# A change to a kernel

A Trainium2 kernel in raw Bass. Each change is traced through the code before it is run; then its result is given, and at the end why.

## The inputs

From the reference program:

~~~python
D_MODEL = 1024
BATCH = 1
SEQ = 256
DEPTH = 2
HEAD_DIM = 64
N_HEADS_A = 8
N_HEADS_B = 8
MOBA_BLOCK = 256
MOBA_TOPK = 3
MOBA_QCHUNK = 32
DILATED_PAIRS = ((128, 1), (512, 4), (2048, 16))
BAND_BLOCK = 128
ROPE_THETA = 10000.0
GDN_QK_HEADS = 8
GDN_V_HEADS = 16
GDN_HEAD_DIM = 128
GDN_CONV = 4
GDN_CHUNK = 64
N_EXPERTS = 32
N_GROUPS = 4
EXPERTS_PER_GROUP = N_EXPERTS // N_GROUPS
TOP_K = 2
D_FF_EXPERT = 512
MOE_BLOCK = 256
LN_EPS = 1e-5
NORM_EPS = 1e-6
NEG = -1e30
N_EVEN = (DEPTH + 1) // 2
N_ODD = DEPTH // 2
AB_HEADS = N_HEADS_A + N_HEADS_B
AB_IN = 3 * AB_HEADS * HEAD_DIM
AB_OUT = AB_HEADS * HEAD_DIM
GDN_QK = GDN_QK_HEADS * GDN_HEAD_DIM
GDN_V = GDN_V_HEADS * GDN_HEAD_DIM
GDN_CONV_CH = 2 * GDN_QK + GDN_V
GDN_IN = GDN_CONV_CH + GDN_V + 2 * GDN_V_HEADS
DEEPNORM_ALPHA = (2.0 * DEPTH) ** 0.25
DEEPNORM_BETA = (8.0 * DEPTH) ** -0.25
kernel_name = "moba_dilated_gdn_grouped_moe_deepnorm"
f32 = jnp.float32
_drawn_inputs = setup_inputs
def setup_inputs(seed: int = 0) -> dict:
    key = jax.random.key(seed)
    ks = jax.random.split(key, 20)
    def nrm(k, shape, scale):
        return jax.random.normal(k, shape, f32) * scale
    beta = DEEPNORM_BETA
    dt = jnp.exp(jax.random.uniform(ks[6], (N_ODD, GDN_V_HEADS), f32, math.log(1e-3), math.log(1e-1)))
    return {
        "x": nrm(ks[0], (BATCH, SEQ, D_MODEL), 1.0),
        "ab_w_in": nrm(ks[1], (N_EVEN, D_MODEL, AB_IN), D_MODEL ** -0.5),
        "ab_w_out": nrm(ks[2], (N_EVEN, AB_OUT, D_MODEL), beta * AB_OUT ** -0.5),
        "gdn_w_in": nrm(ks[3], (N_ODD, D_MODEL, GDN_IN), D_MODEL ** -0.5),
        "gdn_conv_w": nrm(ks[4], (N_ODD, GDN_CONV, GDN_CONV_CH), GDN_CONV ** -0.5),
        "gdn_a_log": jnp.log(jax.random.uniform(ks[5], (N_ODD, GDN_V_HEADS), f32, 1.0, 16.0)),
        "gdn_dt_bias": dt + jnp.log(-jnp.expm1(-dt)),
        "gdn_norm_g": 1.0 + nrm(ks[7], (N_ODD, GDN_HEAD_DIM), 0.02),
        "gdn_w_out": nrm(ks[8], (N_ODD, GDN_V, D_MODEL), beta * GDN_V ** -0.5),
        "mix_ln_g": 1.0 + nrm(ks[9], (DEPTH, D_MODEL), 0.02),
        "mix_ln_b": nrm(ks[10], (DEPTH, D_MODEL), 0.02),
        "router_w": nrm(ks[11], (D_MODEL, N_EXPERTS), D_MODEL ** -0.5),
        "router_bias": nrm(ks[12], (N_EXPERTS,), 0.01),
        "moe_w1": nrm(ks[13], (DEPTH, N_EXPERTS, D_MODEL, D_FF_EXPERT), D_MODEL ** -0.5),
        "moe_w3": nrm(ks[14], (DEPTH, N_EXPERTS, D_MODEL, D_FF_EXPERT), D_MODEL ** -0.5),
        "moe_w2": nrm(ks[15], (DEPTH, N_EXPERTS, D_FF_EXPERT, D_MODEL), beta * D_FF_EXPERT ** -0.5),
        "ffn_ln_g": 1.0 + nrm(ks[16], (DEPTH, D_MODEL), 0.02),
        "ffn_ln_b": nrm(ks[17], (DEPTH, D_MODEL), 0.02),
    }
def setup_inputs(seed=0):
    import zlib
    import numpy as np
    out = dict(_drawn_inputs(seed))
    spreads = {}
    factors = {'gdn_norm_g': 8.0}
    for name, (base, spread) in spreads.items():
        noise = np.random.default_rng([zlib.crc32(name.encode()), seed]).standard_normal(out[name].shape)
        drawn = base * np.exp(spread * noise) if base else spread * noise
        out[name] = __import__('jax').numpy.asarray(drawn.astype(out[name].dtype))
    for name, factor in factors.items():
        out[name] = (out[name] * factor).astype(out[name].dtype)
    return out
~~~

## The kernel

This version passes the check below. Parts that the changes do not touch are left out, as marked.

~~~python
from contextlib import ExitStack
import numpy as np
import concourse.bass as bass
from concourse import mybir
F32 = mybir.dt.float32
BF16 = mybir.dt.bfloat16
I32 = mybir.dt.int32
U32 = mybir.dt.uint32
U8 = mybir.dt.uint8
ALU = mybir.AluOpType
ACT = mybir.ActivationFunctionType
AX = mybir.AxisListType.X
P = 128
D = 1024
SEQ = 256
NT = SEQ // P
DJ = D // P
HALF = 512
# ... lines 19 to 26 left out
VH = 16
# ... lines 28 to 38 left out
GDN_COLS = (2, 3, 0, 1, 4, 5, 6, 7, 8, 9, 10, 11)
# ... lines 40 to 43 left out
TILES = P // CAP
Q = D // TILES
FH = HALF // TILES
# ... lines 47 to 104 left out
for _n, _w in (("ident", P), ("ones", P), ("upper", P), ("mask_a", 384), ("mask_b", 384), ("cos", 64), ("sin", 64),
# ... lines 106 to 108 left out
N_CONST = _at
def tables():
# ... lines 111 to 115 left out
    put("ident", p == np.arange(P)[None])
# ... lines 117 to 132 left out
class Own:
    def __init__(self, eng, sem):
        self.eng, self.sem, self.n, self.loop = eng, sem, 0, None
    def __call__(self, ins):
        ins.then_inc(self.sem, 1)
        self.n += 1
    def wait(self):
        self.eng.wait_ge(self.sem, self.n if self.loop is None else self.loop + self.n)
# ... lines 141 to 143 left out
def build(nc, a, out):
    with ExitStack() as ctx:
        def sb(name, shape, dt=F32):
            return ctx.enter_context(nc.sbuf_tensor(name, shape, dt))
        def sem(name):
            return ctx.enter_context(nc.semaphore(name))
        ring = sb("ring", [P, RING, DJ, HALF])
# ... lines 151 to 154 left out
        held = sb("held", [P, DJ, HALF])
        arena = sb("arena", [P, 72 * 256])
        const = sb("const", [P, N_CONST])
# ... lines 158 to 169 left out
        psum = [ctx.enter_context(nc.psum_tensor(f"bank{i}", [P, HALF], F32)) for i in range(8)]
        def k(name):
            at, w = COLS[name]
            return const[:, at:at + w]
        ident = k("ident")
# ... lines 175 to 188 left out
        qk_tok = area(32, [NT, HALF])
        rot = area(36, [NT, HALF])
# ... lines 191 to 204 left out
        y_e = gates[:, 64:64 + Q]
        pos = gates[:, 64 + Q:].rearrange("p (t e) -> p t e", t=NT)
# ... lines 207 to 209 left out
        spare = [area(24 + 16 * i, [DJ, HALF]) for i in range(SLOTS - RING)]
        spare += [held[:], xy[:].rearrange("p (j n) -> p j n", j=DJ), area(8, [DJ, HALF])]
# ... lines 212 to 233 left out
        both = scratch([NT, NE])
# ... lines 235 to 247 left out
        zt = area(32, [2 * GROUPS, HALF])
# ... lines 249 to 259 left out
        YS = y_flat[:, 0:D].rearrange("p (m j) -> p m j", m=INV)
        YS2 = y_flat.rearrange("p (m j) -> p m j", m=INV)
        v_new = (y_flat.rearrange("p (h d) -> p h d", h=VH), r[:, :, 1])
        squared = xy[:, 0:NT * D].rearrange("p (k d) -> p k d", k=4)
        gate_at = 0
        def gates_of(shape):
            nonlocal gate_at
            n = int(np.prod(shape))
            view = gates[:, gate_at:gate_at + n]
            gate_at += n
            if len(shape) == 1:
                return view
            return view.rearrange("p (a b) -> p a b", a=shape[0])
        ba_add = gates_of([32])
        a_log = gates_of([VH])
        g_norm = gates_of([1])
        ba = gates_of([NT, 32])
        ba_ln = gates_of([NT, 32])
        ln_beta = gates_of([NT, VH])
        decay = gates_of([NT, VH])
        col_bias = gates_of([NT, VH])
        ln_k = gates_of([NT, GH])
        norm_k = gates_of([NT, GH])
        eps_q = gates_of([NT, GH])
        rms = gates_of([2 * GROUPS, 4])
        cw = k("mask_a")[:, 0:P]
        wba = k("mask_a")[:, P:3 * P].rearrange("p (j n) -> p j n", j=DJ)
        cw_in = const[:, COLS["cos"][0]:COLS["cos"][0] + P]
        flag = sb("flag", [P, 2, 2], I32)
        ident_in, const_in, small_in, ln_in, gdn_in, out_done = (
            sem(n) for n in ("ident_in", "const_in", "small_in", "ln_in", "gdn_in", "out_done"))
        slot_full = [sem(f"slot_full{i}") for i in range(SLOTS + len(HELD))]
        x_half = [sem(f"x_half{t}") for t in range(NT)]
        first_in = [sem(f"first_in{i}") for i in range(2)]
# ... lines 294 to 299 stand in the diff
        proj_ps, rope_sb, v_sb, tr_ps, qkT_sb = (sem(n) for n in ("proj_ps", "rope_sb", "v_sb", "tr_ps", "qkT_sb"))
        s_ps, s_read, max_sb, exp_sb, p_sb = (sem(n) for n in ("s_ps", "s_read", "max_sb", "exp_sb", "p_sb"))
        pT_ps, pT_sb, o_ps, oT_sb = (sem(n) for n in ("pT_ps", "pT_sb", "o_ps", "oT_sb"))
        lgT_ps, lgT_sb, lg_ps, sc_sb, a_sb, rank_ps, flag_sb = (
            sem(n) for n in ("lgT_ps", "lgT_sb", "lg_ps", "sc_sb", "a_sb", "rank_ps", "flag_sb"))
        cw_ps, cw_sb = sem("cw_ps"), sem("cw_sb")
        ba_ps, ba_sb, bt_ps, min_sb, sp_sb, g_sb, gr_ps, gr_sb, gc_sb, lnk_sb, col_sb, epq_sb = (
            sem(n) for n in ("ba_ps", "ba_sb", "bt_ps", "min_sb", "sp_sb", "g_sb", "gr_ps", "gr_sb", "gc_sb", "lnk_sb",
                             "col_sb", "epq_sb"))
        ffn_ln_in = sem("ffn_ln_in")
        nr_sb, nr_ps, nk_sb = sem("nr_sb"), sem("nr_ps"), sem("nk_sb")
        x_first = sem("x_first")
        cv_ps, xc_sb, cv_sb, ce_sb, si_sb, sq_sb, ss_ps, vt_ps, r_sb = (
            sem(n) for n in ("cv_ps", "xc_sb", "cv_sb", "ce_sb", "si_sb", "sq_sb", "ss_ps", "vt_ps", "r_sb"))
        row_ps, dt_sb, kk_ps, la_sb = (sem(n) for n in ("row_ps", "dt_sb", "kk_ps", "la_sb"))
        TR_sb, TT_sb, lv_ps, lv_act, lv_dve = (sem(n) for n in ("TR_sb", "TT_sb", "lv_ps", "lv_act", "lv_dve"))
        s1_ps, v1_sb, s2_ps, r2_sb, s3_ps, v2_sb = (
            sem(n) for n in ("s1_ps", "v1_sb", "s2_ps", "r2_sb", "s3_ps", "v2_sb"))
        og_ps, sqr_sb, sum_sb, rms_sb, go_sb, gt_ps, gt_sb, mid_ps = (
            sem(n) for n in ("og_ps", "sqr_sb", "sum_sb", "rms_sb", "go_sb", "gt_ps", "gt_sb", "mid_ps"))
        z_ps, zt_sb, zs_sb = sem("z_ps"), sem("zt_sb"), sem("zs_sb")
        class Moe:
            def __init__(self, sems, runs=0, experts=0):
                (self.pick,
                 self.gpick,
                 self.gathered,
                 self.gpT_ps,
                 self.xe,
                 self.gpt,
                 self.w1_used,
                 self.h_ps,
                 self.sig,
                 self.hm,
                 self.hT_ps,
# ... lines 334 to 341 left out
        def moe_sems(name):
            return [sem(f"{name}_{s}") for s in ("pick", "gpick", "gathered", "gpT_ps", "xe", "gpt", "w1_used", "h_ps", "sig", "hm", "hT_ps",
# ... lines 344 to 347 left out
        more_full = [[sem(f"more{layer}_full{i}") for i in range(RING)] for layer in range(2)]
# ... lines 349 to 361 left out
        def _(sp):
# ... lines 363 to 372 left out
            def load_experts(layer, first_free, early=()):
# ... lines 374 to 387 left out
                sp.wait_ge(x_ready, 4 * layer + 2)
# ... lines 389 to 423 left out
            sp.dma_start(ident, a["const"][:, 0:P]).then_inc(ident_in, 16)
            for t in range(NT):
                sp.dma_start(x[:, t], a["x"][0, t * P:(t + 1) * P, :]).then_inc(x_half[t], 16)
            src = rows(a["ab_w_in"][0], slice(0, HALF))
            for i in range(2):
                sp.dma_start(ring[:, slot_att(0), 4 * i:4 * i + 4], src[:, 4 * i:4 * i + 4]).then_inc(first_in[i], 16)
            sp.dma_start(const[:, P:], a["const"][:, P:]).then_inc(const_in, 16)
            for g in range(2):
                for w in range(3):
                    if g or w:
                        load_att(3 * g + w, rows(a["ab_w_in"][0], slice(w * D + g * HALF, w * D + (g + 1) * HALF)))
# ... lines 435 to 437 left out
            for h in range(2):
                sp.wait_ge(proj_ps, 2 * h + 2)
                load_att(6 + h, tiles(a["ab_w_out"][0], slice(h * HALF, (h + 1) * HALF)))
# ... lines 441 to 450 left out
            load_experts(0, free_for_moe0, early)
            load_more(0)
            for u in range(12):
                if u < 3:
                    e, m = divmod(LN_AT + 1 + u, 3)
                    sp.wait_ge((fast[0].w1_used, fast[0].h_ps, fast[0].y_ps)[m], LN_FREE + e - LN_AT // 3)
                elif u < 11:
                    sp.wait_ge(cv_ps, 2 * (u - 3) + 2)
                else:
                    sp.wait_ge(z_ps, 2)
                col = GDN_COLS[u] * HALF
                load_gdn(u, rows(a["gdn_w_in"][0], slice(col, col + HALF)))
                if u == 2:
                    sp.wait_ge(fast[0].w1_used, OWN + 1)
                    load_unit(1, 3 * OWN)
            for g in range(2):
                for h in range(2):
                    u = 12 + 2 * g + h
                    if u < 15:
                        sp.wait_ge(z_ps, 2 * (u - 12) + 4)
                    else:
                        sp.wait_ge(s3_ps, GROUPS)
                        load_unit(1, 0)
                        sp.wait_ge(og_ps, 2 * GROUPS)
                    load_gdn(u, tiles(a["gdn_w_out"][0][g * D:(g + 1) * D], slice(h * HALF, (h + 1) * HALF)))
            def free_for_moe1(u):
                if u < 3:
                    sp.wait_ge(og_ps, 2 * GROUPS)
                elif u < 5:
                    sp.wait_ge(gt_ps, 2 * GROUPS)
                elif u < 7:
                    sp.wait_ge(mid_ps, u - 4)
                else:
                    sp.wait_ge(mix_ps, 12)
# ... lines 485 to 493 stand in the diff
                dst = lnp[n]
                pool.dma_start(dst[:, 0], g.partition_broadcast(P)).then_inc(ln_in, 16)
                pool.dma_start(dst[:, 1], b.partition_broadcast(P)).then_inc(ln_in, 16)
            nc.gpsimd.memset(head_one[:, 0:1], 0.0)
            nc.gpsimd.memset(head_one[:, 1:2], 1.0)
            nc.gpsimd.memset(head_one[:, 2:], 0.0)
            nc.gpsimd.memset(flag[:], 0).then_inc(init, 1)
            nc.gpsimd.memset(eps[:, 0:1], GDN_EPS)
            nc.gpsimd.memset(eps[:, 1:2], 1.5).then_inc(init, 1)
            pool.wait_ge(proj_ps, 1)
            pool.dma_start(rw[:], a["router_w"].rearrange("(c p) e -> p c e", p=P)).then_inc(small_in, 16)
            pool.dma_start(rbias[:], a["router_bias"].partition_broadcast(P)).then_inc(small_in, 16)
            pool.wait_ge(s_ps, HEADS)
            load_ln(0, a["mix_ln_g"][0], a["mix_ln_b"][0])
            pool.wait_ge(fast[0].h_ps, NE)
            pool.dma_start(cw_in, a["gdn_conv_w"][0].rearrange("w (c p) -> (w c) p", p=P)).then_inc(gdn_in, 16)
            nc.gpsimd.memset(ba_add[:, 0:VH], 0.0).then_inc(init, 1)
            src = a["gdn_w_in"][0][:, QKV_CH + 2048:QKV_CH + 2080]
            pool.dma_start(wba, src.rearrange("(p j) n -> p j n", j=DJ)).then_inc(gdn_in, 16)
            pool.dma_start(ba_add[:, VH:2 * VH], a["gdn_dt_bias"][0].partition_broadcast(P)).then_inc(gdn_in, 16)
            pool.dma_start(a_log, a["gdn_a_log"][0].partition_broadcast(P)).then_inc(gdn_in, 16)
            pool.dma_start(g_norm, a["gdn_norm_g"].rearrange("o d -> d o")).then_inc(gdn_in, 16)
            pool.wait_ge(x_ready, 4)
            for n in range(2):
                nc.gpsimd.memset(xc[:, n, :, 0:TAPS - 1], 0.0).then_inc(init, 1)
            nc.gpsimd.memset(X, 0.0).then_inc(init, 1)
            pool.wait_ge(init, 6)
            nc.gpsimd.memset(y_flat[:, D:2 * D:BLK + 1], 1.0).then_inc(init, 1)
            nc.gpsimd.memset(TT, 0.0).then_inc(init, 1)
            pool.wait_ge(vt_ps, GH)
            nc.gpsimd.memset(TR[0:BLK, :, BLK:2 * BLK], 0.0).then_inc(init, 1)
            pool.wait_ge(gt_ps, 2 * GROUPS)
            load_ln(2, a["mix_ln_g"][1], a["mix_ln_b"][1])
        @block.tensor
        def _(pe):
            mm, transpose = nc.tensor.matmul, nc.tensor.transpose
            def att_ready(u):
# ... lines 531 to 536 stand in the diff
                elif n % 2 and t:
                    pe.wait_ge(x_first, n // 2 + 1)
                else:
                    pe.wait_ge(x_ready, 2 * (n - 1) + 1 + t)
                    if n == 2 and t:
                        pe.wait_ge(y_sb, 2 * n)
                for j in range(DJ):
                    if n % 2 and t and j == DJ // 2:
                        pe.wait_ge(x_ready, 2 * n)
                    of = x[:, t, j * P:(j + 1) * P] if n % 2 else x[:, t, j::DJ]
                    last = transpose(psum[xT_bank(n, 2 * t + j // 4)][:, j % 4 * P:(j % 4 + 1) * P], of, ident)
                    if j % 4 == 3:
                        last.then_inc(xT_ps, 1)
            def xT_ready(n, j):
                pe.wait_ge(xT_sb, 3 * n + 3)
                if j >= 4:
                    pe.wait_ge(xT_last, n + 1)
            def attention():
                pe.wait_ge(ident_in, 16)
                for t in range(NT):
                    transpose_x(0, t)
                order = [(0, 0), (0, 1), (0, 2), (1, 0), (1, 1), (1, 2)]
                qk = [n for n in range(6) if order[n][1] < 2]
                def project(n, t, js=range(DJ)):
                    if js[0] == 0:
                        if n:
                            att_ready(n)
                            if order[n - 1][1] < 2:
                                pe.wait_ge(rope_sb, 2 * qk.index(n - 1) + t + 1)
                            else:
                                pe.wait_ge(v_sb, 2 * (n // 3 - 1) + t + 1)
                    for j in js:
                        if n == 0:
                            xT_ready(0, j)
# ... lines 571 to 575 left out
                def transpose_qk(n, t):
# ... lines 577 to 580 left out
                    for q in range(4):
                        last = transpose(psum[QK_BANKS[t]][:, q * P:(q + 1) * P], qk_tok[:, t, q * P:(q + 1) * P], ident)
                    last.then_inc(tr_ps, 1)
                def scores(pair):
# ... lines 585 to 588 left out
                    for t in range(NT):
                        for e in range(2):
                            part = slice(e * DH, (e + 1) * DH)
# ... lines 592 to 595 left out
                def transpose_p(h):
# ... lines 597 to 599 left out
                    for q in range(3):
                        last = transpose(psum[2][:, q * P:(q + 1) * P], s_sb[:, h % 4, q * P:(q + 1) * P], ident)
# ... lines 602 to 620 left out
                for n in range(3):
                    for t in range(NT):
                        project(n, t)
                    if n:
                        for t in range(NT):
                            transpose_qk(n - 1, t)
                for s in range(TURNS):
                    if s in (3, 5, 7, 9):
                        transpose_qk(3 + (s - 3) // 4, (s - 3) // 2 % 2)
                    if head_at(s) is not None and s % 2 == 0:
                        scores(head_at(s) // 2)
                    if head_at(s - 5) is not None and s % 2:
                        values(head_at(s - 5) // 2)
                    if head_at(s - 3) is not None:
                        transpose_p(head_at(s - 3))
                    if s < 12:
                        project(3 + s // 4, s // 2 % 2, range(4 * (s % 2), 4 * (s % 2) + 4))
                    elif s < 20:
                        if s == 14:
                            pe.wait_ge(v_sb, 4)
                        if s == 12:
                            pe.wait_ge(qkT_sb, 8)
                            pe.wait_ge(oT_sb, PAIRS // 2)
                            for h in range(2):
                                att_ready(6 + h)
                        i = s - 12
                        output(i // 4, i // 2 % 2, range(2 * (i % 2), 2 * (i % 2) + 2))
                pe.wait_ge(oT_sb, PAIRS)
                for t in range(NT):
                    for h in range(2):
                        output(t, h, range(PAIRS // 2, PAIRS)).then_inc(mix_ps, 1)
            def router(layer):
                pe.wait_ge(small_in, 32)
                n = 1 + 2 * layer
# ... lines 655 to 660 stand in the diff
                        if t:
                            xT_ready(n, j)
                        q = j % TILES
                        last = mm(psum[5 + 2 * t][q * NE:(q + 1) * NE, 0:P], rw[:, j], xT[:, j, t * P:(t + 1) * P],
                                  start=(j < TILES), stop=(j >= TILES), tile_position=(0, q * NE))
                    last.then_inc(lgT_ps, 1)
                for t in range(NT):
                    pe.wait_ge(lgT_sb, NT * layer + t + 1)
                    last = mm(psum[6][:, t * NE:(t + 1) * NE], lgT[:, t], k("stack"), start=True, stop=True)
                last.then_inc(lg_ps, 1)
                def residual(h):
# ... lines 672 to 677 stand in the diff
                mm(r[:, NE:2 * NE], ones_b[:], both_b[:, 0], start=True, stop=False)
                mm(r[:, NE:2 * NE], upper_b[:], both_b[:, 1], start=False, stop=True)
                mm(r[:, 2 * NE:3 * NE], ones_b[:], both_b[:, 0], start=True, stop=False)
                mm(r[:, 2 * NE:3 * NE], ones_b[:], both_b[:, 1], start=False, stop=True).then_inc(rank_ps, 1)
                residual(3)
            def gather(s, b, wait):
                pe.wait_ge(s.pick, wait + s.e)
                for t in range(NT):
                    by_j = x[:, t].rearrange("p (q j) -> p j q", j=DJ)
                    for h in range(TILES):
                        last = mm(psum[4][h * CAP:(h + 1) * CAP, 0:Q].rearrange("p (c q) -> p c q", c=2), pick[:, b, t],
                           by_j[:, h::TILES], start=(t == 0), stop=(t == NT - 1), tile_position=(0, h * CAP))
                last.then_inc(s.gathered, 1)
                pe.wait_ge(s.gpick, wait + s.e)
                for t in range(NT):
                    last = transpose(psum[5][:, t * P:(t + 1) * P],
                                     gpick[:, b, t].rearrange("p d s -> p (d s)"), ident)
                last.then_inc(s.gpT_ps, 1)
            def turn_tokens(s, wait):
                pe.wait_ge(s.xe, wait)
                for c in range(2):
                    last = transpose(psum[4][:, Q + c * P:Q + (c + 1) * P], xe[:, c], ident)
                last.then_inc(s.hT_ps, 1)
            def scatter(s, b, wait, stop=False):
                pe.wait_ge(s.y, wait + s.g)
                pe.wait_ge(s.gpt, wait + s.g)
                for t in range(NT):
                    for h in range(TILES):
                        part = slice(h * CAP, (h + 1) * CAP)
                        last = mm(psum[h][:, t * Q:(t + 1) * Q], gpT[part, b, t], y_e[part], start=False, stop=stop and t == NT - 1,
                                  skip_group_check=not (stop and t == NT - 1), tile_position=(h * CAP, 0))
                return last
            def experts(s, steps, slot_of, full, whole):
                def turn(i, cs, ends):
                    for c in cs:
                        n, b = i * GROUP + c, c % GROUP
                        ends_here = ends and c == cs[-1]
                        slots = [slot_of(3 * (n if ends else c) + m) for m in range(3)]
                        filled = [full(i, c, m) for m in range(3)]
# ... lines 717 to 722 stand in the diff
                                    last = mm(psum[5][h * CAP:(h + 1) * CAP, m * FH:(m + 1) * FH], xeT[:, j],
                                              slot_tile(slots[m])[:, j, h // 2 * SEQ + h % 2:(h // 2 + 1) * SEQ:2],
                                              start=(j == 0), stop=(j == DJ - 1), tile_position=(0, h * CAP))
                            last.then_inc((s.w1_used, s.h_ps)[m], 1)
                        scatter(s, (b - 1) % GROUP, n + 1)
                        pe.wait_ge(s.hm, n + (1 + s.e))
                        transpose(psum[6][:, 0:P], hm, ident).then_inc(s.hT_ps, 1)
                        if not ends_here:
                            gather(s, (b + 1) % GROUP, n + 2)
                        pe.wait_ge(s.hT, n + (1 + s.e))
                        pe.wait_ge(*filled[2])
                        w2 = w2_view(slots[2])
                        for g in range(TILES):
                            for h in range(TILES):
                                last = mm(psum[7][h * CAP:(h + 1) * CAP, 0:Q], hT[:, g],
                                          w2[:, g // 2, g % 2, h * Q:(h + 1) * Q],
                                          start=(g == 0), stop=(g == TILES - 1), tile_position=(0, h * CAP))
                        last.then_inc(s.y_ps, 1)
                        if not ends_here:
                            turn_tokens(s, i * (2 * GROUP) + (2 * c + 3 + 2 * s.e))
                gather(s, 0, 1)
                turn_tokens(s, 1 + 2 * s.e)
                with pe.Fori(0, whole) as i:
                    turn(i, range(GROUP), False)
                turn(whole, range(steps - whole * GROUP), True)
                scatter(s, (steps - 1) % GROUP, steps + 1, True).then_inc(s.scattered, 1)
            def moe(layer):
                router(layer)
                def full(i, c, m):
                    if isinstance(i, int):
                        u = 3 * (i * GROUP + c) + m
                        slot = slot_moe(layer, u)
                        before = 0 if u in HELD else turn_of(u // 3) // DEPTH
                        return slot_full[slot], 16 * (MOE_BASE[layer][slot] + 1 + before)
                    slot = slot_moe(layer, 3 * c + m)
                    return slot_full[slot], i * 16 + 16 * (MOE_BASE[layer][slot] + 1)
                def more_ready(i, c, m):
                    each = 16 if m == 2 else 32
                    return more_full[layer][2 * c + m // 2], i * each + each
                experts(fast[layer], NE, lambda u: slot_moe(layer, u), full, OWN // GROUP)
                pe.wait_ge(flag_sb, layer + 1)
                over = pe.value_load(flag[0:1, layer, 0:1])
                with pe.If(over > CAP):
                    pe.wait_ge(more[layer].y, 1 + more[layer].g)
                    for h in range(TILES):
                        mm(psum[h][:], ident, y[:, :, h * Q:(h + 1) * Q], start=True, stop=False)
                    experts(more[layer], NIT - NE, lambda u: slot_more(layer, u), more_ready, (NIT - NE - 1) // GROUP)
                with pe.Else():
                    pe.nop()
                pe.sem_inc(mix_ps, 4)
            def conv_weights():
# ... lines 774 to 781 stand in the diff
                    for j in range(DJ):
                        q = j % TILES
                        last = mm(psum[6][q * 32:(q + 1) * 32, 0:SEQ], wba[:, j], xT[:, j],
                                  start=(j < TILES), stop=(j >= TILES), tile_position=(0, q * 32))
                    last.then_inc(ba_ps, 1)
                def gate_tokens():
                    pe.wait_ge(ba_sb, 1)
                    for t in range(NT):
                        last = mm(psum[5][:, t * 32:(t + 1) * 32], ba_T[:, t * P:(t + 1) * P], k("stack"),
                                  start=True, stop=True)
                    last.then_inc(bt_ps, 1)
                def decay_sums():
                    pe.wait_ge(g_sb, 1)
                    col, row = psum[5][:, 64:96], psum[4][0:VH, 0:SEQ]
                    mm(col[:, 0:VH], k("uincl"), decay[:, 0], start=True, stop=True)
                    mm(col[:, VH:], k("ones"), decay[:, 0], start=True, stop=False)
                    mm(col[:, VH:], k("uincl"), decay[:, 1], start=False, stop=True)
                    mm(row[:, 0:P], decay[:, 0], k("uincl"), start=True, stop=True)
                    mm(row[:, P:], decay[:, 0], k("ones"), start=True, stop=False)
                    mm(row[:, P:], decay[:, 1], k("uincl"), start=False, stop=True).then_inc(gr_ps, 1)
                def project(n, i):
                    if i == 0:
                        if n >= 2:
                            pe.wait_ge(xc_sb, 3 * (n - 1))
                        if n % 2 == 0:
                            gdn_ready(n // 2)
                    ch = (2 * n + i) % 4
                    for j in range(DJ):
                        if (n, i, j) == (6, 0, DJ // 2):
                            turn_norms(0)
                        last = mm(psum[n % 2][:, i * SEQ:(i + 1) * SEQ],
                                  ring[:, slot_gdn(n // 2), j, ch * P:(ch + 1) * P], xT[:, j],
                                  start=(j == 0), stop=(j == DJ - 1))
                    if i:
                        last.then_inc(cv_ps, 1)
# ... lines 817 to 822 left out
                def turn_norms(w):
                    pe.wait_ge(nr_sb, w + 1)
                    for t in range(NT):
                        last = transpose(psum[2 + w][:, SEQ + t * P:SEQ + (t + 1) * P], norm_rows[w][:, t * P:(t + 1) * P], ident)
                    last.then_inc(nr_ps, 1)
                def decay_rows(hk):
# ... lines 829 to 833 left out
                    for e in range(2):
                        h = 2 * hk + e
                        bank = psum[6 + e][:, 0:384]
                        mm(bank, head_bf[0:G_ROWS, h:h + 1].to_broadcast([G_ROWS, P]),
                           g_row[0:G_ROWS].rearrange("p x c -> p (x c)"), start=True, stop=False)
                        last = mm(bank.rearrange("p (x c) -> p x c", x=3)[:, 0:3:2], mask_bf[:], ident_bf[:],
                                  start=False, stop=True)
                    last.then_inc(row_ps, 1)
                def products(w, hk):
# ... lines 843 to 850 left out
                    bank = psum[4 + hk % 2]
                    mm(bank[:, 0:SEQ], gq[:, 0, hk, 0:P], gq[:, w, hk], start=True, stop=True)
                    mm(bank[:, SEQ:384], gq[:, 0, hk, P:SEQ], gq[:, w, hk, P:SEQ], start=True, stop=True).then_inc(kk_ps, 1)
                def v_tokens(m):
# ... lines 855 to 860 left out
                    for t in range(NT):
                        for e in range(2):
                            last = transpose(psum[2 + m % 2][:, (2 * t + e) * P:(2 * t + e + 1) * P],
                                             vT[:, m % 2, e, t * P:(t + 1) * P], ident)
# ... lines 865 to 916 left out
                def part(q, n=1):
                    return slice(q * BLK, (q + n) * BLK)
                def place(banks, per, m, rows_):
                    w = HALF // per
# ... lines 921 to 987 left out
                def gated_transpose(i):
                    g, t = i // 2, i % 2
                    pe.wait_ge(go_sb, 4 * (i + 1))
                    for hh in range(4):
                        last = transpose(psum[O_BANKS[g][t]][:, hh * P:(hh + 1) * P], go[:, 4 * g + hh, t], ident)
# ... lines 993 to 1025 left out
        def _(act):
# ... lines 1027 to 1049 left out
            def attention():
# ... lines 1051 to 1056 left out
                def evacuate_v(g, t):
                    act.wait_ge(proj_ps, 6 * g + 4 + t + 1)
                    copy(vtk[:, t, g * HALF:(g + 1) * HALF], psum[4 + t][:]).then_inc(v_sb, 1)
# ... lines 1060 to 1088 left out
            def moe(layer):
# ... lines 1090 to 1095 left out
                def experts(s, steps):
                    with act.Fori(0, steps) as n:
                        act.wait_ge(s.gathered, n + (1 + s.e))
                        copy(xe.rearrange("p c q -> p (c q)"), psum[4][:, 0:Q]).then_inc(s.xe, 1)
                        act.wait_ge(s.hT_ps, n * 2 + (1 + 2 * s.e))
                        copy(xeT.rearrange("p j s -> p (j s)"), psum[4][:, Q:2 * Q]).then_inc(s.xe, 1)
# ... lines 1102 to 1113 left out
            def gdn():
# ... lines 1115 to 1119 left out
                def taps(n):
# ... lines 1121 to 1124 left out
                    bank = psum[n % 2][:].rearrange("p (i t) -> p i t", i=2)
                    copy(xc[:, n % 2, :, TAPS - 1:], bank).then_inc(xc_sb, 1)
                    for i in range(2):
                        at = (TAPS - 1) * 32 + conv_block(n, i)
                        copy(cv[:, n % 2, i], bank[:, i], scale=cw[:, at:at + 1]).then_inc(xc_sb, 1)
                def decays(hk):
                    act.wait_ge(row_ps, hk + 1)
                    for e in range(2):
                        h = 2 * hk + e
                        bank = psum[6 + e][:, 0:384].rearrange("p (x c) -> p x c", x=3)
                        do(LA[:, h, 1, 0:2], bank[:, 0:2], ACT.Exp, bias=col_bias[:, 0, h:h + 1]).then_inc(dt_sb, 1)
                        do(LA[:, h, 1, 2], bank[:, 2], ACT.Exp, bias=col_bias[:, 1, h:h + 1]).then_inc(dt_sb, 1)
# ... lines 1137 to 1197 left out
                def part(q, n=1):
                    return slice(q * BLK, (q + n) * BLK)
                def tile_of(bank, per, rows_):
                    return psum[bank][rows_].rearrange("p (m j) -> p m j", m=per)
# ... lines 1202 to 1245 left out
                nc.scalar.preload_act_table_set(name)
            attention()
            table("natural_log_exp_and_others")
            inverse_root(0)
            moe(0)
            table("natural_log_exp_and_others")
            inverse_root(1)
            gdn()
            table("natural_log_exp_and_others")
            inverse_root(2)
            moe(1)
            table("natural_log_exp_and_others")
            inverse_root(3)
        @block.vector
        def _(dve):
            v = nc.vector
            own = Own(dve, own_dve)
            def last_xT(n):
                dve.wait_ge(xT_ps, 4 * n + 4)
                v.tensor_copy(xT[:, 4:8, P:SEQ], psum[3][:].rearrange("p (j t) -> p j t", j=4)).then_inc(xT_last, 1)
            def layer_norm(n):
                pieces = TILES if n % 2 else 2
                w_ = D // pieces
                def summed(t, h):
                    return psum[h][:, t * Q:(t + 1) * Q] if n % 2 else y[:, t, h * HALF:(h + 1) * HALF]
                def gained(t):
                    for h in range(pieces):
                        col = slice(h * w_, (h + 1) * w_)
                        ins = v.scalar_tensor_tensor(out=y[:, t, col], in0=summed(t, h), scalar=mv[:, t, 0:1],
                                                     in1=gain[:, col], op0=ALU.subtract, op1=ALU.mult)
                        if n % 2 and h == pieces - 1:
                            ins.then_inc(y_sb, 1)
                            dve.wait_ge(y_sb, 2 * n + t + 1)
                        else:
# ... lines 1280 to 1291 stand in the diff
                        if n % 2 == 0:
                            dve.wait_ge(mix_ps, 4 * n + 2 * t + h + 1)
                        col = slice(h * HALF, (h + 1) * HALF)
                        if n % 2 == 0:
                            ins = v.scalar_tensor_tensor(out=y[:, t, col], in0=x[:, t, col], scalar=ALPHA,
                                                         in1=psum[(GDN_OUT if n else ATT_OUT) + 2 * h + t][:],
                                                         op0=ALU.mult, op1=ALU.add)
                            if h:
                                ins.then_inc(y_sb, 1)
                                dve.wait_ge(y_sb, 2 * n + t + 1)
                            else:
                                own.link(ins)
                        own(v.bn_stats(stats[:, t, h], summed(t, h)))
                    own.wait()
                    own.link(v.bn_aggr(mv[:, t], stats[:, t, 0:pieces]))
                    v.tensor_scalar(out=spread[:, t, 0:1], in0=mv[:, t, 1:2], scalar1=LN_EPS, scalar2=None,
                                    op0=ALU.add).then_inc(var_sb, 1)
                    v.tensor_scalar(out=spread[:, t, 3:4], in0=mv[:, t, 1:2], scalar1=LN_EPS, scalar2=-0.5,
                                    op0=ALU.add, op1=ALU.mult).then_inc(var_sb, 1)
                    if t == 0:
                        dve.wait_ge(ffn_ln_in if n % 2 else ln_in, 32 * (n // 2 + 1))
                    gained(t)
                    own.wait()
                    scaled(t)
            def attention():
                last_xT(0)
                dve.wait_ge(const_in, 16)
                cos = k("cos").rearrange("p (t a h d) -> p t a h d", t=NT, a=1, h=1)
                sin = k("sin").rearrange("p (t a h d) -> p t a h d", t=NT, a=1, h=1)
                def rotate(i):
                    n, t = 3 * (i // 4) + i // 2 % 2, i % 2
                    dve.wait_ge(proj_ps, 2 * n + t + 1)
                    if i >= 2:
                        dve.wait_ge(tr_ps, i - 1)
# ... lines 1326 to 1335 left out
                    own.link(v.tensor_tensor(out=o4[:, :, 1], in0=o4[:, :, 1], in1=r4[:, :, 0], op=ALU.add))
# ... lines 1337 to 1339 left out
                for s in range(TURNS):
# ... lines 1341 to 1365 left out
                    if s == 10:
# ... lines 1367 to 1369 left out
                        for x_ in range(2):
                            own(v.tensor_copy(ident_bf[:, x_], ident))
                        own(v.tensor_copy(head_bf[:], k("stack")[:, 0:VH]))
                layer_norm(0)
            def route(layer):
# ... lines 1375 to 1385 left out
                own.link(v.tensor_scalar(out=scores, in0=scores, scalar1=1.0, scalar2=None, op0=ALU.add))
                own.link(v.reciprocal(scores, scores))
                own.link(v.tensor_tensor(out=sel, in0=scores, in1=over(rbias[:], NT, 1), op=ALU.add))
# ... lines 1389 to 1392 left out
                own.link(v.tensor_tensor(out=gsum[:, :, 0:NG], in0=top[:, :, :, 0], in1=top[:, :, :, 1], op=ALU.add))
# ... lines 1394 to 1404 left out
                own.link(v.tensor_reduce(out=ing, in_=by_group, axis=AX, op=ALU.add))
# ... lines 1406 to 1413 left out
                own.link(v.tensor_tensor(out=pair, in0=loh[:, :, 0], in1=loh[:, :, 1], op=ALU.add))
# ... lines 1415 to 1418 left out
                own.link(v.tensor_reduce(out=gs, in_=t32, axis=AX, op=ALU.add))
                dve.wait_ge(rank_ps, layer + 1)
                own.link(v.scalar_tensor_tensor(out=sel, in0=psum[6][:, 0:2 * NE].rearrange("p (t e) -> p t e", t=NT),
                                                scalar=1.0, in1=both, op0=ALU.add, op1=ALU.mult))
                own(v.tensor_scalar(out=pos, in0=sel, scalar1=-1.0, scalar2=None, op0=ALU.add))
                own(v.reciprocal(gs, gs))
                own.wait()
            def experts(layer, s, steps, base):
# ... lines 1427 to 1443 left out
                if base:
                    for h in range(TILES):
                        o2(v.tensor_copy(y[:, :, h * Q:(h + 1) * Q], psum[h][:].rearrange("p (t q) -> p t q", t=NT)))
                    for q in range(1, PASSES):
                        o2(v.tensor_scalar(out=pos_more[:, :, (q - 1) * NE:q * NE], in0=pos,
                                           scalar1=-1.0 * q * CAP, scalar2=None, op0=ALU.add))
# ... lines 1450 to 1475 left out
                def turn(i, bs, ends):
                    for b in bs:
                        n = i * GROUP + b
                        last = ends and b == bs[-1]
# ... lines 1480 to 1484 left out
                        o2.link(v.scalar_tensor_tensor(out=eh, in0=eh, scalar=1.0, in1=psum[5][:, 0:FH], op0=ALU.add,
# ... lines 1486 to 1493 left out
                        o2.link(v.tensor_copy(y_e, psum[7][:, 0:Q]))
# ... lines 1495 to 1512 left out
            def gdn():
                last_xT(2)
                dve.wait_ge(cw_sb, 1)
                def part(q, n=1):
                    return slice(q * BLK, (q + n) * BLK)
                def gate_inputs():
# ... lines 1519 to 1521 left out
                    own.link(v.tensor_tensor(out=ba, in0=psum[5][:, 0:64].rearrange("p (t n) -> p t n", t=NT),
                                             in1=ba_add.unsqueeze(1).to_broadcast([P, NT, 32]), op=ALU.add))
                    v.scalar_tensor_tensor(out=ba_ln, in0=ba, scalar=-1.0, in1=ba, op0=ALU.mult,
                                           op1=ALU.min).then_inc(min_sb, 1)
                def gate_logs():
# ... lines 1527 to 1529 left out
                    own.link(v.scalar_tensor_tensor(out=decay, in0=ba[:, :, VH:], scalar=0.0, in1=ba_ln[:, :, VH:],
                                                    op0=ALU.max, op1=ALU.add))
# ... lines 1532 to 1534 left out
                def silu(m):
# ... lines 1536 to 1540 left out
                    v.scalar_tensor_tensor(out=dst, in0=ce[:, b], scalar=1.0, in1=cv[:, b], op0=ALU.add,
                                           op1=ALU.mult).then_inc(si_sb, 1)
                def conv(n):
                    b = n % 2
                    dve.wait_ge(xc_sb, 3 * (n + 1))
                    for tap in range(TAPS - 1):
                        for i in range(2):
                            at = tap * 32 + conv_block(n, i)
                            ins = v.scalar_tensor_tensor(out=cv[:, b, i], in0=xc[:, b, i, tap:tap + SEQ],
                                                         scalar=cw[:, at:at + 1], in1=cv[:, b, i], op0=ALU.mult,
                                                         op1=ALU.add)
# ... lines 1552 to 1556 left out
                def decayed(w, hk):
# ... lines 1558 to 1560 left out
                    two = slice(2 * hk, 2 * hk + 2)
                    bank = psum[4 + hk % 2][:, 0:384].rearrange("p (x c) -> p x c", x=3)
                    v.tensor_tensor(out=LA[:, two, w], in0=bank.unsqueeze(1).to_broadcast([P, 2, 3, P]), in1=LA[:, two, 1],
                                    op=ALU.mult).then_inc(la_sb, 1)
                def z_gated(i):
                    dve.wait_ge(zt_sb, i + 1)
                    v.scalar_tensor_tensor(out=zt[:, i], in0=zt[:, i], scalar=1.0, in1=psum[i % 2][:], op0=ALU.add,
# ... lines 1568 to 1587 left out
                for n in range(16):
# ... lines 1589 to 1616 left out
                    if n == 11:
                        dve.wait_ge(nr_ps, 2)
                        for t in range(NT):
                            turned = psum[3][:, SEQ + t * P:SEQ + (t + 1) * P].rearrange("p (q s) -> p q s", q=4)
                            v.tensor_scalar(out=eps_q[:, t].rearrange("p (r q) -> p r q", r=2),
                                            in0=turned[:, :, 0:2].rearrange("p q r -> p r q"), scalar1=GDN_EPS,
                                            scalar2=GDN_EPS * 4 * GD * GD / 4, op0=ALU.add, op1=ALU.mult).then_inc(epq_sb, 1)
# ... lines 1624 to 1654 left out
                def tile_of(bank, per, rows_):
                    return psum[bank][rows_].rearrange("p (m j) -> p m j", m=per)
# ... lines 1657 to 1683 left out
                for i in range(2 * GROUPS + 1):
                    if i < 2 * GROUPS:
                        g, t = i // 2, i % 2
                        dve.wait_ge(sqr_sb, i + 1)
                        own.link(v.tensor_reduce(out=rms[:, i], in_=squared[:, i % 2].rearrange("p (h d) -> p h d", h=4), axis=AX,
                                                 op=ALU.add))
                        both_e = rms[:, i].rearrange("p (k e) -> p k e", e=2)
                        v.tensor_tensor(out=both_e, in0=both_e,
                                        in1=eps_q[:, t, 2 * g:2 * g + 2].unsqueeze(2).to_broadcast([P, 2, 2]),
                                        op=ALU.add).then_inc(sum_sb, 1)
# ... lines 1694 to 1707 left out
def kernel(**inputs):
# ... lines 1709 to 1711 left out
    const = tables()
    arrays = {name: np.ascontiguousarray(inputs[name]) for name in _INPUTS}
    arrays["const"] = const
# ... lines 1715 to 1720 left out
~~~

## The check

Each version is built for the chip and then run in the instruction-level simulator with its race detector on. The run must end, and the outputs must be finite and agree with the reference within bounds. A version can fail by a data race, a semaphore race, a deadlock, NaN or inf, wrong values, a read of memory that it has not written, or a refusal by the build. The simulator fills memory that was never written with NaN and refuses most reads of bytes that still belong to an earlier tile.

## Change 1, to the kernel above

~~~diff
--- before.py
+++ after.py
@@ -294,6 +294,7 @@
         init = sem("init")
         own_act, own_dve = sem("own_act"), sem("own_dve")
         x_ready = sem("x_ready")
+        out_half = sem("out_half")
         xT_ps, xT_sb, xT_last = sem("xT_ps"), sem("xT_sb"), sem("xT_last")
         y_sb, var_sb, rstd_sb = sem("y_sb"), sem("var_sb"), sem("rstd_sb")
         mix_ps = sem("mix_ps")
@@ -485,9 +486,11 @@
             load_experts(1, free_for_moe1, (0,))
             load_more(1)
             for t in range(NT):
-                sp.wait_ge(x_ready, 7 + t)
-                sp.dma_start(out[0, t * P:(t + 1) * P, :], x[:, t]).then_inc(out_done, 16)
-            sp.wait_ge(out_done, 16 * NT)
+                for h in range(2):
+                    sp.wait_ge(out_half if h == 0 else x_ready, t + 1 if h == 0 else 7 + t)
+                    col = slice(h * HALF, (h + 1) * HALF)
+                    sp.dma_start(out[0, t * P:(t + 1) * P, col], x[:, t, col]).then_inc(out_done, 16)
+            sp.wait_ge(out_done, 2 * 16 * NT)
         @block.gpsimd
         def _(pool):
             def load_ln(n, g, b):
@@ -531,6 +534,9 @@
                 pe.wait_ge(slot_full[slot_att(u)], 16 * ATT_FILL[u])
             def gdn_ready(u):
                 pe.wait_ge(slot_full[slot_gdn(u)], 16 * GDN_FILL[u])
+            def fill_wait(bank, count):
+                for _ in range(count):
+                    mm(bank[:, 0:3 * P], ident, const[:, 0:3 * P], start=True, stop=True)
             def transpose_x(n, t):
                 if n == 0:
                     pe.wait_ge(x_half[t], 16)
@@ -655,6 +661,7 @@
                 for t in range(NT):
                     transpose_x(n, t)
                     if t == 0:
+                        fill_wait(psum[2], 8)
                         pe.wait_ge(xT_sb, 3 * n + 2)
                         pe.wait_ge(y_sb, 2 * n)
                     for j in range(DJ):
@@ -672,6 +679,7 @@
                     mm(psum[h][:], k("alpha"), x[:, :, h * Q:(h + 1) * Q], start=True, stop=False)
                 for h in range(3):
                     residual(h)
+                fill_wait(psum[4], 6)
                 pe.wait_ge(a_sb, layer + 1)
                 r = psum[6]
                 mm(r[:, 0:NE], upper_b[:], both_b[:, 0], start=True, stop=True)
@@ -717,6 +725,8 @@
                         pe.wait_ge(s.xe, i * (2 * GROUP) + (2 * c + 2 + 2 * s.e))
                         pe.wait_ge(s.gpt, n + (2 + s.g))
                         for m in range(2):
+                            if m == 1 and ends:
+                                fill_wait(psum[6], 6)
                             pe.wait_ge(*filled[m])
                             for j in range(DJ):
                                 for h in range(TILES):
@@ -774,8 +784,10 @@
                 pe.wait_ge(gdn_in, 80)
                 transpose(psum[7][:, 0:P], cw_in, ident).then_inc(cw_ps, 1)
             def gdn():
+                fill_wait(psum[6], 14)
                 transpose_x(2, 0)
                 conv_weights()
+                fill_wait(psum[6], 4)
                 transpose_x(2, 1)
                 def gate_columns():
                     xT_ready(2, DJ - 1)
@@ -1280,12 +1292,12 @@
                             own(ins)
                 def scaled(t):
                     dve.wait_ge(rstd_sb, 2 * n + t + 1)
-                    parts = 2 if n % 2 == 0 and t else 1
+                    parts = 2 if n == 3 or n % 2 == 0 and t else 1
                     for h in range(parts):
                         col = slice(h * D // parts, (h + 1) * D // parts)
                         v.scalar_tensor_tensor(out=x[:, t, col], in0=y[:, t, col], scalar=spread[:, t, 1:2],
                                                in1=shift[:, col], op0=ALU.mult,
-                                               op1=ALU.add).then_inc(x_ready if h == parts - 1 else x_first, 1)
+                                               op1=ALU.add).then_inc(x_ready if h == parts - 1 else out_half if n == 3 else x_first, 1)
                 gain, shift = lnp[n][:, 0], lnp[n][:, 1]
                 for t in range(NT):
                     for h in range(pieces):
~~~

### Trace

1. The diff, in order.
- Semaphores: `out_half` is added.
- SP tail: each output tile goes out in two 512-column DMAs. The first waits on `out_half`, the second on `x_ready`, and the final wait becomes `2 * 16 * NT`.
- PE: new helper `fill_wait(bank, count)` issues fp32 matmuls of `ident` against `const[:, 0:3 * P]` into `bank[:, 0:384]`.
- Router: 8 fills into `psum[2]` after `transpose_x(n, 0)`.
- Router: 6 fills into `psum[4]` before the `a_sb` wait.
- Experts: 6 fills into `psum[6]` when `m == 1 and ends`.
- GDN: 14 fills into `psum[6]` at the start, then 4 more after `conv_weights()`.
- DVE `scaled`: `n == 3` is split in two, and its first half increments `out_half`.

2. Is the output split counted correctly? For n=3, `parts` is 2 for both t, because `n == 3 or (n % 2 == 0 and t)`. With t=0, h=0 increments `out_half` to 1 and h=1 increments `x_ready` to 7. With t=1 they become 2 and 8. SP waits for out_half 1, x_ready 7, out_half 2, x_ready 8: an exact match. For n=2, t=1, h=0 the nested conditional still picks `x_first`, reaching 2 after LN 0 and LN 2; `x_first, n // 2 + 1` needs 1 at n=1 and 2 at n=3. Nothing else in the printed code increments `out_half`.

3. Could a DMA read columns not yet written? Half 0 covers columns 0:512 in both the DVE write (`h * D // 2`) and the DMA (`h * HALF`). The second DVE write touches 512:1024 only, disjoint from the DMA in flight. Four DMAs give 64, and the wait is 64. This is the full sum on `out_done`, so mixed engine completions cannot satisfy it early. The four DRAM rectangles are disjoint.

4. Is the fill legal, and are its operands written? The stationary operand is 128x128 fp32, the moving operand 128x384 fp32, and the output 384 fp32 columns: 1536 bytes within a 2 KiB bank. The `COLS` list starts with `ident`, `ones`, `upper`, so 0:384 are those three if each is P wide; the list prints them before `mask_a` (`("ident", P), ("ones", P), ("upper", P)`). The GDN overlays `cw`, `wba` and `cw_in` lie in `mask_a`, `cos` and `sin`, beyond column 384. `ident` arrives by `ident_in`, awaited by PE. The rest arrives by `const_in`, awaited by DVE before rotation; PE then waits on `rope_sb` in `project`, long before the first router. Values are finite constants, so the fills create no NaN.

5. Router fill into `psum[2]`: who may still read it? At n=1, `transpose_x(1, 0)` waits for x_ready 1, so LN 0 is done with t=0 but may still be reading t=1 sums from `psum[ATT_OUT + 2 * h + 1]`. The fill precedes `pe.wait_ge(y_sb, 2 * n)`, so that wait does not protect it. Is bank 2 a t=1 bank? `ATT_OUT` is not printed. For any even base, t=1 banks are odd, so bank 2 either holds t=0 (already read) or is outside the group. The existing `y_sb` wait directly before `psum[5]` is written fits base 4, with t=1 banks 5 and 7. The same parity argument serves `GDN_OUT` at n=3.

6. Could the fill overwrite transposes not yet copied out? `transpose_x(n, 0)` writes `xT_bank(n, 0)` and `(n, 1)`; that function is not printed. `last_xT` reads `psum[3]` for index 3, the shape of an identity map, which puts bank 2 at index 2, written later by `transpose_x(n, 1)`. Those transposes follow the fills on PE, and matmuls complete in program order, as the Trainium skill's page on TensorE states. Earlier bank 2 data, such as `transpose_p`, had to pass to SBUF before the second half of the output projection: `pe.wait_ge(oT_sb, PAIRS)`.

7. Router fill into `psum[4]`. By this point PE has passed `y_sb >= 2n`, so any layer-norm sum in bank 4 has been read. It has also passed `xT_ready(n, j)` up to j=7, so every transpose bank is evacuated. The next writer is `gather`, whose t=0 matmuls use `start=True`. The residual groups left open are in banks 0 to 2; a start clears bits only in its own bank, so their accumulation survives. Residual 2 itself starts afresh in bank 2.

8. Experts fill into `psum[6]`. Its live content is the `hm` transpose in columns 0:128. In turn n−1, PE transposes and then waits for `s.hT, (n-1) + 1 + s.e`, the evacuation count for that transpose, before w2. The fill in turn n comes afterwards and before turn n's own transpose. Could the first final-phase turn still find rank counts in bank 6? For the fast pass `whole` is `OWN // GROUP`, so the counts predate the whole loop, and PE has since waited on DVE products such as `pick` and `hm`. The `more` pass starts later still. Between m=0 and m=1 the `psum[5]` group of m=0 has stopped, and bank 6 is separate.

9. GDN fills. The first 14 follow `moe(0)`: the last `psum[6]` transpose was evacuated under `s.hT`, and LN 1 reads `psum[h]` for h 0 to 3 only. Bank 6 has no reader.

10. Could the second 4 destroy `transpose_x(2, 0)` output? That transpose waits only for x_ready 3, while LN 1 still reads t=1 columns of banks 0 to 3. Its banks must therefore be among 4 to 7. `conv_weights` writes `psum[7]` immediately after it with no printed evacuation wait, which speaks against 7. Of 4, 5 and 6, a pair is used; the printed lines do not show which. A consecutive shift of index 0 and 1 by four gives 4 and 5, leaving 6 free until `ba` is written there after `xT_ready`. This place stays unproved.

11. Remaining resources. The change adds one semaphore. The names that can be counted come under the 256 on the core, of which some are reserved, though the `Moe` list is partly hidden. PE increments and waits are untouched by the fills, so no cycle arises; every fill is issued without a semaphore, and later PE increments cover it in order.

12. Weighing. The output split closes by count. The fills go into banks idle at those points and are overwritten with fresh starts. The riskiest access is the 4-fill burst in `psum[6]` between the two transposes of n=2, resting on the unprinted `xT_bank`; next is bank 2 before `y_sb`, covered by `pe.wait_ge(x_ready, 2 * (n - 1) + 1 + t)` and the bank parity. No printed line shows a conflict, so the forecast is that the version passes.

Verdict before the run: it passes the check (chance of passing: 83 in 100).

### Result

The version passed the check.

## Why change 1 passed

A near version failed with a data race:

~~~text
PsumBankConflict: PSUM bank conflict (core 0): PE WRITE(bank7) and the earlier DVE READ(bank7) both use PSUM bank 7, partitions 0-31, and nothing orders them: the earlier instruction is DVE instruction #417 and engine PE is only synchronized with DVE instructions through #416.
Prior Instruction I-6758 : DVE TensorCopy wait:S[moe_y_ps]>=R[DVE_tmp_6693] out=[dt.float32@const_set+832:[[1600, 128], [1, 256]]] in=[dt.float32@bank7_set:[[512, 128], [1, 256]]]  update:S[moe_own]++1
[cut]
~~~

From that version to this one:

~~~diff
--- before.py
+++ after.py
@@ -535,7 +535,7 @@
             def gdn_ready(u):
                 pe.wait_ge(slot_full[slot_gdn(u)], 16 * GDN_FILL[u])
-            def fill_wait(bank, count, a=0, b=4 * P):
+            def fill_wait(bank, count):
                 for _ in range(count):
-                    mm(bank[:, a:b], ident, const[:, a:b], start=True, stop=True)
+                    mm(bank[:, 0:3 * P], ident, const[:, 0:3 * P], start=True, stop=True)
             def transpose_x(n, t):
                 if n == 0:
@@ -662,4 +662,5 @@
                     transpose_x(n, t)
                     if t == 0:
+                        fill_wait(psum[2], 8)
                         pe.wait_ge(xT_sb, 3 * n + 2)
                         pe.wait_ge(y_sb, 2 * n)
@@ -679,4 +680,5 @@
                 for h in range(3):
                     residual(h)
+                fill_wait(psum[4], 6)
                 pe.wait_ge(a_sb, layer + 1)
                 r = psum[6]
@@ -725,5 +727,5 @@
                         for m in range(2):
                             if m == 1 and ends:
-                                fill_wait(psum[7], 8, Q, 2 * Q)
+                                fill_wait(psum[6], 6)
                             pe.wait_ge(*filled[m])
                             for j in range(DJ):
@@ -783,8 +785,8 @@
                 transpose(psum[7][:, 0:P], cw_in, ident).then_inc(cw_ps, 1)
             def gdn():
-                fill_wait(psum[6], 10)
+                fill_wait(psum[6], 14)
                 transpose_x(2, 0)
                 conv_weights()
-                fill_wait(psum[6], 3)
+                fill_wait(psum[6], 4)
                 transpose_x(2, 1)
                 def gate_columns():
~~~

The easiest place to break is the filler inside `experts`. It is issued under `if m == 1 and ends`, after the waits on `s.xe` and `s.gpt`, but before `scatter` reaches `pe.wait_ge(s.y, wait + s.g)`.

The near version wrote `fill_wait(psum[7], 8, Q, 2 * Q)` there. Bank 7 holds the previous expert's w2 product, which DVE reads with `v.tensor_copy(y_e, psum[7][:, 0:Q])`. The message's DVE TensorCopy of 256 columns from bank 7, waiting on `moe_y_ps`, is very likely that copy. PE was ordered only through DVE #416 and the read is #417: the ordering wait comes later, in `scatter`. Columns `Q:2 * Q` are disjoint from those read but gave no protection. The deciding rule is in the message and also in the Trainium skill's PSUM page: conflicts go by bank and quadrant, not by address.

This version uses `fill_wait(psum[6], 6)`. Bank 6's previous `hm` transpose is consumed before PE passes `pe.wait_ge(s.hT, n + (1 + s.e))` in the preceding turn, ahead of the w2 matmuls. The next `hm` transpose follows the fill on PE. The ordinary w2 matmuls into bank 7 come after `scatter`'s `s.y` wait, so they do not meet the hazard.

On a chip. No chip run of this version is shown, and a pass in the simulator leaves that open.

The trace in hindsight. The forecast was right. Step 8 decided it: turn n−1 waits for `s.hT` at (n−1) + 1 + `s.e`, and the fill of turn n comes after that.



Steps 5, 6 and 10 rested on left-out `ATT_OUT` and `xT_bank`; the even base, the identity map and "4 and 5" were guesses. Step 8 also leaned on an evacuation whose increment of `s.hT` is not printed. The pass settles for the simulator that the fills into bank 2 and the 4-fill burst into bank 6 meet no unordered access; it does not print the bank map. The trace checked bank 6 but never noted that the later `s.y` wait leaves bank 7 unavailable there.

To carry over. When filler matmuls are placed ahead of existing waits, check for the chosen bank that its last reader was ordered by a wait PE has already passed; using other columns of a bank still being read does not help.
